# Two modulated attention layers with residual projections and split-fp32 matmuls

A Trainium2 kernel in Tile, and a series of changes to it. Each change is traced through the code, then its result is given.

The kernel runs a differential-attention layer A and a masked, biased attention layer B over 16 head groups, each with projections, gating and an output projection. Class `K` records its instructions on a `Plan`; `depend` derives edges from tile names and regions, `order` picks a sequence that respects edges and slots, and `issue` emits it. Fp32 products are formed from `F32R` high and low parts: ScalarE copies the high part, and VectorE or GpSimd subtracts to get the low part. Apart from the constants in `cst`, SBUF tiles come from one pool whose tags have the buffer counts in `BUFS`, or 2, while PSUM pools for projections (`pj`), general banks (`m`) and scores share the eight banks. `later` and `tick` delay the stages of one head group so that they interleave with the projections of the next.

## The inputs

The reference program's inputs, by name, type and shape:

~~~text
x: float32 [1, 512, 1024]
c: float32 [1, 1024]
ctx: float32 [1, 256, 1024]
c_ctx: float32 [1024]
mod_w: float32 [2, 1024, 3072]
mod_b: float32 [2, 3072]
norm_g: float32 [2, 1024]
a_w_in: float32 [1, 1024, 8192]
a_w_out: float32 [1, 2048, 1024]
a_qn_g: float32 [1, 64]
a_kn_g: float32 [1, 64]
a_lam: float32 [1, 4, 64]
a_subln_g: float32 [1, 128]
b_w_in: float32 [1, 1024, 8192]
b_w_out: float32 [1, 2048, 1024]
b_qn_g: float32 [1, 64]
b_kn_g: float32 [1, 64]
b_rpb: float32 [1, 32, 15, 31]
c_w_in: float32 [0, 1024, 6144]
c_conv_w: float32 [0, 4, 2048]
c_conv_b: float32 [0, 2048]
c_wq: float32 [0, 512, 4, 4]
c_wk: float32 [0, 512, 4, 4]
c_wv: float32 [0, 512, 4, 4]
c_gate_w: float32 [0, 2, 6144, 8]
c_gate_b: float32 [0, 2, 8]
c_mhn_g: float32 [0, 2048]
c_skip: float32 [0, 2048]
c_w_out: float32 [0, 2048, 1024]
~~~

## The kernel

This version passes the check below. Parts that the changes do not touch are left out, as marked.

~~~python
import math
from bisect import insort
from contextlib import ExitStack
from heapq import heappop, heappush
import concourse.bass as bass
import concourse.tile as tile
from concourse import mybir
from concourse.masks import make_identity
F32 = mybir.dt.float32
F32R = mybir.dt.float32r
AF = mybir.ActivationFunctionType
ALU = mybir.AluOpType
AX = mybir.AxisListType
PSUM = bass.MemoryType.PSUM
DRAM = bass.MemoryType.DRAM
P = 128
D = 1024
KT = 8
NG = 16
EPS = 1e-6
LAM_INIT = 0.8 - 0.6 * math.exp(-0.3 * 0)
BIG = 1e30
LATS = (1, 2)
def bc(ap, shape):
    return ap.broadcast_to(shape)
BUFS = dict(x8=2, wraw=2, whi=11, wlo=11, u=6, wT=4, qT=3, K=2, V=6, Z=5, ss=4, rs=4, nm=4,
            oT=1, y=1, yT=1, sq=1, t2=1, braw=1, tab=1, tab2=1)
LAG = dict(pw=2.5, pv=1.5, po=0.5, py=1.5, qka=2, qkb=3, b1=2, b2=1.5, b3=1, bo=0.5, by=3)
AT = dict(a0=8, a1=11, a2=11, a3=0, b0=6, b1=9, b2=9, b3=0, s0=5, s1=7, c0=2, c1=7, sa=0, cg=2, ch=9, c2=9, cv=1)
FILL_A, FILL_B = (0, 1, 2, 3, 5, 7, 9, 11, 13, 15, 16, 17), (2, 4, 6, 8, 10, 11, 12, 13)
START_DVE = (0,)
DIRECT = (0, 2, 3, 4)
MODTAG = ('bm', 'K', 'bm', 'K', 'wT', 'wT')
OPEN = 6
Y0 = 3
SC0 = 0
XL = 1
NEXT = ((1, 2), (0, 1, 2), (1, 2), (0, 1, 2))
U_ACT = ((0, 0), (2, 0))
X_POOL, W_POOL, STAT_POOL = (2, 5, 6, 7, 9, 10, 11), (0, 1, 2, 3), ()
POOL_A, POOL_B = (), (0, 2)
class Pool:
    def __init__(self, pool, rec, bufs=None, behind=()):
        self.pool, self.rec, self.bufs, self.behind, self.names = pool, rec, bufs, behind, set()
    def tile(self, shape, dtype, name, tag):
        bufs = self.bufs or BUFS.get(tag, 2)
        t = self.pool.tile(shape, dtype, name=name, tag=tag, bufs=bufs)
        self.rec.slots.append((t.name, (id(self), tag), bufs))
        self.names.add(t.name)
        for p in self.behind:
            self.rec.behind.setdefault(t.name, set()).update(p.names)
        return t
ENGINES = dict(tensor="PE", vector="DVE", scalar="ACT", gpsimd="POOL", sync="SP")
AFTER = {("PE", "DVE"): 196, ("PE", "ACT"): 197, ("DVE", "PE"): 205, ("ACT", "PE"): 200, ("ACT", "DVE"): 100, ("DVE", "ACT"): 130,
         ("ACT", "POOL"): 61, ("DVE", "POOL"): 155, ("POOL", "DVE"): 60, ("POOL", "ACT"): 60, ("DVE", "DVE"): 127,
         ("POOL", "POOL"): 96, ("ACT", "ACT"): 130, ("PE", "PE"): 0}
WINDOW = 3413
def is_ap(x):
    return hasattr(x, "start_partition")
class Op:
    def __init__(self, engine, name, f, args, kw):
        self.engine, self.f, self.args, self.kw = engine, f, args, kw
        out = kw["out"] if "out" in kw else args[0]
        self.writes = [out] + ([kw["accum_out"]] if "accum_out" in kw else [])
        self.reads = [x for x in args + tuple(kw.values()) if is_ap(x) and all(x is not w for w in self.writes)]
        self.cost = self.estimate(name)
    def estimate(self, name):
        out, reads, e = self.writes[0], self.reads, self.engine
        n = math.prod(out.shape[1:])
        psum = any(x.space == PSUM for x in [out] + reads)
        if e == "PE":
            half = 0.5 if reads[0].dtype == F32R and reads[0].shape[0] == 64 else 1
            return 2.5 + half * n * (1 if reads[0].dtype == F32R else 2 if name == "transpose" else 4) / 2.4 if n > 2 else 260
        if e == "ACT":
            return n / 1.2 + (51 if psum else 93) + 93 * (len(self.writes) - 1 + name.startswith("act") * (len(reads) - 1))
        if e == "DVE":
            if name == "tensor_reduce":
                return math.prod(reads[0].shape[1:]) / 0.96 + 66
            if name in ("tensor_scalar", "tensor_copy", "memset") and not psum:
                return n / 1.92 + 69 + 60 * (len(reads) - 1)
            return n / 0.96 + (129 if len(reads) > 2 else 69)
        if e == "POOL":
            if any(x == ALU.pow for x in self.args):
                return 300 + 165 * n
            return n * 0.83 + 36 if name == "memset" else n * 2.1 + 150
        return max(56, math.prod(out.shape) / 90)
class Rec:
    def __init__(self, plan, engine, real):
        self.plan, self.engine, self.real = plan, engine, real
    def __getattr__(self, name):
        def note(*a, **k):
            op = Op(self.engine, name, getattr(self.real, name), a, k)
            op.behind = self.plan.fence
            self.plan.ops.append(op)
        return note
class Plan:
    def __init__(self, tc):
        self.tc, self.ops, self.slots, self.fence, self.behind = tc, [], [], set(), {}
        for n, e in ENGINES.items():
            setattr(self, n, Rec(self, e, getattr(tc.nc, n)))
    def touching(self, tiles):
        names = {t.name for t in tiles}
        return {i for i, op in enumerate(self.ops) if any(x.name in names for x in op.writes + op.reads)}
    @staticmethod
    def region(x):
        dims = list(x.ap)
        if x.space == DRAM:
            return 0, 1, x.offset, x.offset + sum(s * (n - 1) for s, n in dims) + 1
        lo = x.offset % math.prod(x.tensor.shape[1:])
        hi = lo + 1 + sum(s * (n - 1) for s, n in dims[1:] if s > 0)
        lo += sum(s * (n - 1) for s, n in dims[1:] if s < 0)
        if x.space == PSUM:
            return 0, P, 0, 1
        p = x.start_partition
        p = p() if callable(p) else p
        return p, p + dims[0][1], lo, hi
    def depend(self):
        seen, by = {}, {}
        for i, op in enumerate(self.ops):
            op.after = set(op.behind)
            names = {x.name for x in op.writes + op.reads}
            for x in names:
                by.setdefault(x, []).append(i)
                for old in self.behind.get(x, ()):
                    op.after.update(by.get(old, ()))
            at = [(x, self.region(x), w) for w, xs in ((True, op.writes), (False, op.reads)) for x in xs]
            for x, r, w in at:
                for kind in (0, 1) if w or x.space == PSUM else (1,):
                    for q, j in seen.setdefault(x.name, ([], []))[kind]:
                        if (w or kind or self.ops[j].engine != op.engine) and r[0] < q[1] and q[0] < r[1] and r[2] < q[3] and q[2] < r[3]:
                            op.after.add(j)
            at = [(x.name, r, w) for x, r, w in at]
            for name, r, w in at:
                if w:
                    for kind in (0, 1):
                        seen[name][kind][:] = [(q, j) for q, j in seen[name][kind]
                                               if not (r[0] <= q[0] and q[1] <= r[1] and r[2] <= q[2] and q[3] <= r[3])]
            for name, r, w in at:
                seen[name][w].append((r, i))
            op.after.discard(i)
    def order(self):
        ops = self.ops
        self.depend()
        tag = {name: t for name, t, _ in self.slots}
# ... lines 145 to 161 left out
        def offer(i):
            op = ops[i]
            for x in op.tiles - held:
                t, k = tag[x], place[x] - bufs[tag[x]]
                if place[x] > taken[t] or k >= len(freed[t]):
                    stuck[t].append(i)
                    return
                if k >= 0:
                    op.ready = max(op.ready, freed[t][k])
            heappush(soon[op.engine], (op.ready, i))
        def again(t):
            again_, stuck[t] = stuck[t], []
            for i in again_:
                offer(i)
# ... lines 176 to 225 left out
    def issue(self):
        with self.tc.manual_schedule():
            for i in self.order():
                op = self.ops[i]
                op.f(*op.args, **op.kw)
class K:
    def __init__(self, tc, A):
        self.tc, self.nc, self.A = tc, Plan(tc), A
    def setup(self, es):
        tc, nc, A = self.tc, self.nc, self.A
        self.cst = es.enter_context(tc.tile_pool(name="cst", bufs=1))
        self.sb = Pool(es.enter_context(tc.tile_pool(name="sb", bufs=2)), nc)
        self.dr = es.enter_context(tc.tile_pool(name="dr", bufs=1, space=DRAM))
        self.pj = Pool(es.enter_context(tc.tile_pool(name="pj", bufs=2, space=PSUM)), nc, 2)
        c = self.cst
        self.yd = [self.dr.tile([8, P, 2, 2, 256], F32, name=f"yd{i}") for i in range(2)]
        self.ye = self.dr.tile([8, P, 2, 1, 256], F32, name="ye")
        self.h1d = self.dr.tile([2, P, KT, 256], F32, name="h1d")
        self.ident = c.tile([P, P], F32, name="ident")
        make_identity(tc.nc, self.ident)
        self.ones = c.tile([P, 1], F32, name="ones")
        nc.vector.memset(self.ones, 1.0)
        self.mhalf = c.tile([P, 16], F32, name="mhalf")
        nc.vector.memset(self.mhalf, -0.5)
    def load_vecs(self):
        nc, A = self.nc, self.A
        self.vecs = []
        for v in range(2):
            t = self.sb.tile([P, D], F32, name=f"cv{v}", tag="bm")
            nc.sync.dma_start(t, A["cvec"][v : v + 1, :].broadcast_to([P, D]))
            th = self.sb.tile([P, D], F32, name=f"cvt{v}", tag="wraw")
            nc.scalar.activation(th, t, AF.Tanh, scale=0.5)
            nc.vector.scalar_tensor_tensor(th, th, 1.0, t, ALU.add, ALU.mult)
            nc.vector.tensor_scalar(t, th, 0.5, None, ALU.mult)
            self.vecs.append(t)
    def mod_init(self):
        nc, A, c = self.nc, self.A, self.cst
        self.e, self.mb, self.ng = [], [], []
        for layer in range(2):
            mb = c.tile([P, 24], F32, name=f"mb{layer}")
            nc.sync.dma_start(mb, A["modb"][layer])
            ng = c.tile([P, KT], F32, name=f"ng{layer}")
            nc.sync.dma_start(ng, A["normg"][layer])
            self.mb.append(mb)
            self.ng.append(ng)
            self.e.append(c.tile([P, 24, 2], F32, name=f"e{layer}"))
    def mod_first(self):
        nc, A, c, sb = self.nc, self.A, self.cst, self.sb
        x = c.tile([P, KT, 2], F32, name="cT")
        nc.sync.dma_start(x, A["cvecT"])
        t = c.tile([P, KT, 2], F32, name="csT")
# ... lines 277 to 279 left out
        s = c.tile([P, KT, 4], F32R, name="cs")
# ... lines 281 to 283 left out
        both = c.tile([4, 2], F32, name="both")
        nc.vector.tensor_reduce(both, pick, AX.X, ALU.add)
        mb1 = c.tile([P, KT], F32, name="mbs")
        nc.vector.tensor_scalar(mb1, self.mb[0][:, 8:16], 1.0, None, ALU.add)
        self.a0, self.b0 = (c.tile([P, KT, 2], F32, name=f"mod0{i}") for i in "ab")
        m = 0
        for n in range(4):
            for part in (1, 0):
                direct = 2 * n + 1 - part in DIRECT
                both_ps = self.pm.tile([P, 512], F32, name="pmod", tag="m")
                ps = both_ps[0 : 2 if direct else 4, 0:256]
                pe = both_ps[:, 256:260].rearrange("p (i v) -> p i v", v=2)
                for q in range(2):
                    raw = sb.tile([P, 4, 256], F32, name="modw", tag=MODTAG[(4 * n + 2 * (1 - part) + q) % len(MODTAG)])
# ... lines 298 to 304 left out
                    for i in range(2):
                        if i:
                            hl = sb.tile([P, 2, 2, 256], F32R, name="mhl", tag="qT")
                            hi, lo = hl[:, 0], hl[:, 1]
                        else:
                            hi, lo = (sb.tile([P, 2, 256], F32R, name="mhl", tag="V") for _ in range(2))
# ... lines 311 to 318 left out
                row = sb.tile([4, 256], F32, name="erow", tag="yT")
# ... lines 320 to 331 left out
    def first_u(self, x, v, u, n, half):
        nc = self.nc
        hi, lo = (t[:, 2 * n : 2 * n + 2] for t in u)
        t = self.sb.tile([P, 2, 256], F32, name="ut", tag="pb")
        for k in range(2):
            a, b = (m[:, 2 * n + k, v : v + 1] for m in (self.a0, self.b0))
            if (half, k) in U_ACT:
                nc.scalar.activation(t[:, k], x[:, k], AF.Identity, bias=b, scale=a)
            else:
                nc.vector.tensor_scalar(t[:, k], x[:, k], a, b, ALU.mult, ALU.add)
        nc.scalar.copy(hi, t)
        nc.vector.tensor_tensor(lo, t, hi, ALU.subtract)
    def scaled(self, x, s, half):
        for n in range(4):
            eng = self.nc.gpsimd if 4 * half + n in X_POOL else self.nc.vector
            eng.tensor_tensor(x[n], x[n], s.unsqueeze(1).broadcast_to([P, 2, 256]), ALU.mult)
    def mod_chunk(self, layer, ch):
        nc, A = self.nc, self.A
        w = self.sb.tile([P, D], F32, name="modw", tag="wraw")
        nc.sync.dma_start(w, A["modw"][layer * 24 + ch - 16])
        for v in range(1 if layer == 1 and ch >= 16 else 2):
            junk = self.sb.tile([P, D], mybir.dt.bfloat16, name="mjunk", tag="pb")
            nc.vector.tensor_tensor_reduce(
                out=junk, in0=w, in1=self.vecs[v], op0=ALU.mult, op1=ALU.add,
                scale=1.0, scalar=0.0, accum_out=self.e[layer][:, ch, v : v + 1])
    def mod_finish(self, layer, v, part):
        nc, c = self.nc, self.cst
        s = slice(8 * part, 8 * part + 8)
        r = c.tile([P, KT], F32, name=f"mod{layer}_{v}_{part}")
        nc.vector.tensor_tensor(r, self.e[layer][:, s, v], self.mb[layer][:, s], ALU.add)
        if part == 1:
            nc.vector.scalar_tensor_tensor(r, r, 1.0, self.ng[layer], ALU.add, ALU.mult)
        return r
    def norm_stats(self, x, tag="qd", on_pool=False):
        nc, sb = self.nc, self.sb
        acc = sb.tile([P, 256], F32, name="nacc", tag="t1")
        part = sb.tile([P, 2, 256], F32, name="npart", tag="oT")
        nc.scalar.activation(part, x[0], AF.Square)
        for kp in range(1, 4):
            sq = sb.tile([P, 2, 256], F32, name="sq", tag="pb")
# ... lines 372 to 374 left out
        bank = self.pm.tile([P, 512], F32, name="ss", tag="m")
# ... lines 376 to 378 left out
        v = sb.tile([P, 2], F32, name="nv", tag="ss")
        nc.vector.tensor_scalar(v, ss, 1.0 / D, EPS, ALU.mult, ALU.add)
        r = sb.tile([P, 2], F32, name="nr", tag="rs")
# ... lines 382 to 384 left out
        s = sb.tile([P, 256], F32, name="ns", tag=tag)
        nc.scalar.copy(s, sp)
        return s
    def make_u(self, x, s, a, b):
        nc, sb = self.nc, self.sb
        hi, lo = (sb.tile([P, KT, 256], F32R, name="u" + n, tag="u") for n in ("hi", "lo"))
        us = [sb.tile([P, 4, 256], F32, name="uf", tag="wT") for _ in range(2)]
# ... lines 392 to 404 left out
    def split_w(self, src, n, shape, eng=None, tag="wraw"):
        nc, sb = self.nc, self.sb
        raw = sb.tile([P, n] + shape, F32, name="wraw", tag=tag)
        nc.sync.dma_start(raw, src)
        out = []
        for i in range(n):
            hi = sb.tile([P] + shape, F32R, name="whi", tag="whi")
            lo = sb.tile([P] + shape, F32R, name="wlo", tag="wlo")
            nc.scalar.copy(hi, raw[:, i])
            (eng or nc.vector).tensor_tensor(lo, raw[:, i], hi, ALU.subtract)
            out.append((hi, lo))
        return out
    def load_w(self, W, name, g, qs, eng=None):
        for q in qs:
            W += self.split_w(self.A[name][g, q], 2, [512], eng)
    def loads(self, Wn, W, layer, g, hs, on_pool):
        for q in range(4):
            n = g + (1 if q == 3 else 2)
            if hs == AT[layer + str(q)] and n < NG:
                self.load_w(W if q == 3 else Wn, "w" + layer, n, (q,), self.nc.gpsimd if q in on_pool else None)
    def project(self, o, W, u, j, kts, c=slice(0, 512)):
        nc = self.nc
        uh, ul = u
        ts = slice(j * P, j * P + P)
        for kt in kts:
            wh, wl = W[kt]
            a, b = wh[:, c], wl[:, c]
            nc.tensor.matmul(o, uh[:, kt, ts], a, start=(kt == 0), stop=False)
            nc.tensor.matmul(o, uh[:, kt, ts], b, start=False, stop=False)
            nc.tensor.matmul(o, ul[:, kt, ts], a, start=False, stop=(kt == KT - 1))
    def later(self, lag, fn, *args):
        self.due.append((self.now + lag, len(self.due), fn, args))
    def tick(self, step=0.5):
        self.now += step
        while True:
            ready = [d for d in self.due if d[0] <= self.now]
            if not ready:
                return
            d = min(ready, key=lambda d: d[:2])
            self.due.remove(d)
            d[2](*d[3])
    def drained(self, gen, fill, hs):
        while self.due:
            self.tick()
            if hs in fill:
                next(gen, None)
            self.tick()
            hs += 1
    def squares(self, x):
        sq = self.sb.tile([P, 2, P], F32, name="sqk", tag="sq")
        self.nc.scalar.activation(sq, x, AF.Square)
        return sq
    def rstd(self, sq):
        nc, sb = self.nc, self.sb
        ss = sb.tile([P, 4], F32, name="ssk", tag="ss")
        nc.vector.tensor_reduce(ss, sq.rearrange("p s (h d) -> p (s h) d", d=64), AX.X, ALU.add)
        nc.gpsimd.tensor_scalar(ss, ss, 1.0 / 64, EPS, ALU.mult, ALU.add)
        rs = sb.tile([P, 4], F32, name="rsk", tag="rs")
        nc.gpsimd.tensor_tensor(rs, ss, self.mhalf[:, 0:4], ALU.pow)
        return rs
    def put_q(self, t, rs, dst):
        self.nc.vector.tensor_tensor(
            dst, t.rearrange("p (h d) -> p h d", d=64).unsqueeze(2).broadcast_to([P, 2, 2, 64]),
            rs.unsqueeze(2).unsqueeze(3).broadcast_to([P, 2, 2, 64]), ALU.mult)
    def put_k(self, t, rs, dst):
        self.nc.vector.tensor_tensor(
            dst.rearrange("p (h d) -> p h d", d=64), t.rearrange("p (h d) -> p h d", d=64),
            rs.unsqueeze(2).broadcast_to([P, 2, 64]), ALU.mult)
    def q_transposed(self, qds):
        nc = self.nc
        pq = self.pm.tile([P, 2, 256], F32, name="pq", tag="m")
        for h in range(2):
            for j in range(2):
                nc.tensor.transpose(pq[:, h, j * P : j * P + P], qds[j][:, h].rearrange("p a d -> p (a d)"), self.ident)
        qT = self.sb.tile([P, 2, 2, 256], F32R, name="qT", tag="qT")
        nc.scalar.copy(qT[:, 0], pq)
        nc.vector.tensor_tensor(qT[:, 1], pq, qT[:, 0], ALU.subtract)
        return qT
    def qk_transposed(self, G, half, qds, ks):
        if qds:
            G["q"][half] = self.q_transposed(qds)
        self.k_transposed(ks, G["KS"], half)
    def k_transposed(self, ks, KS, half):
        nc = self.nc
        pk = self.pm.tile([P, 256], F32, name="pk", tag="m")
        for j in range(2):
            nc.tensor.transpose(pk[:, j * P : j * P + P], ks[j], self.ident)
        s = slice(half * 256, half * 256 + 256)
        nc.scalar.copy(KS[0:64, 0, s], pk[0:64])
        nc.scalar.copy(KS[64:128, 1, s], pk[64:128])
        nc.vector.tensor_tensor(KS[64:128, 0, s], pk[0:64], KS[0:64, 0, s], ALU.subtract)
        nc.vector.tensor_tensor(KS[0:64, 1, s], pk[64:128], KS[64:128, 1, s], ALU.subtract)
    def scaled_heads(self, t, rs, dst):
        self.nc.vector.tensor_tensor(dst.rearrange("p s (h d) -> p (s h) d", d=64), t.rearrange("p (s d) -> p s d", d=64),
                                     rs.unsqueeze(2).broadcast_to([P, 4, 64]), ALU.mult)
    def transposed(self, G, half, qks):
        nc = self.nc
        n = len(qks)
        pt = self.pm.tile([P, n, 256], F32, name="pqk", tag="m")
        for s in range(n):
            for j in range(2):
                nc.tensor.transpose(pt[:, s, j * P : j * P + P], qks[j][:, s] if n == 2 else qks[0][:, j], self.ident)
        out = [(G["KS"][:, :, half * 256 : half * 256 + 256], pt[:, n - 1])]
        if n == 2:
            G["q"][half] = self.sb.tile([P, 2, 256], F32R, name="qTn", tag="qT")
            out.append((G["q"][half], pt[:, 0]))
        for o, x in out:
            nc.scalar.copy(o[:, 0], x)
        for o, x in out:
            nc.vector.tensor_tensor(o[:, 1], x, o[:, 0], ALU.subtract)
    def gate_z(self, pz, dst, mul=None):
        nc = self.nc
        nc.vector.scalar_tensor_tensor(dst, dst, 1.0, pz, ALU.add, ALU.mult)
        if mul is not None:
            nc.gpsimd.tensor_tensor(dst, dst, mul, ALU.mult)
    def gained(self, out, x, g):
        o, i = (a.rearrange("p s (h d) -> p s h d", d=64) for a in (out, x))
        self.nc.vector.tensor_tensor(o, i, g.unsqueeze(2).broadcast_to([P, 2, 2, 64]), ALU.mult)
    def rope(self, ps, t):
        nc, sb = self.nc, self.sb
        v = ps[:, 0:256].rearrange("p (s h d) -> p s h d", s=2, h=2)
        t1 = sb.tile([P, 256], F32, name="t1", tag="t1")
        t2 = sb.tile([P, 256], F32, name="t2", tag="t2")
        sh = [P, 2, 2, 64]
        nc.vector.tensor_tensor(t1.rearrange("p (s h d) -> p s h d", s=2, h=2), v,
                                self.rc[:, t].unsqueeze(2).broadcast_to(sh), ALU.mult)
        for s in range(2):
            o, i = (a[:, s * P : s * P + P].rearrange("p (h t d) -> p h t d", h=2, t=2) for a in (t2, ps))
            w = self.rs_[:, t, s].rearrange("p (t d) -> p t d", t=2).unsqueeze(1).broadcast_to([P, 2, 2, 32])
            nc.vector.tensor_tensor(o, i[:, :, ::-1, :], w, ALU.mult)
        nc.gpsimd.tensor_tensor(t1, t1, t2, ALU.add)
        return t1
    def a_tables(self):
        nc, A, c, sb = self.nc, self.A, self.cst, self.sb
        tab = sb.tile([P, 2, 4, 2, 64], F32, name="tab", tag="tab")
# ... lines 540 to 542 left out
        g = sb.tile([P, 2, 128], F32, name="gq", tag="t1")
        gs = sb.tile([P, 2, 128], F32, name="gqs", tag="t2")
# ... lines 545 to 549 left out
        tab2 = sb.tile([P, 2, P], F32, name="tab2", tag="tab2")
# ... lines 551 to 555 left out
        lv = sb.tile([P, 4, 64], F32, name="lv", tag="sq")
        nc.sync.dma_start(lv, A["lam"].unsqueeze(0).broadcast_to([P, 4, 64]))
        lt = sb.tile([P, 2, 64], F32, name="lt", tag="kk")
        ls = c.tile([P, 2], F32, name="ls")
        nc.vector.tensor_tensor(lt, lv[:, 0:4:2], lv[:, 1:4:2], ALU.mult)
        nc.vector.tensor_reduce(ls, lt, AX.X, ALU.add)
        le = c.tile([P, 2], F32, name="le")
        nc.scalar.activation(le, ls, AF.Exp)
        self.nlam = c.tile([P, 1], F32, name="nlam")
        nc.vector.tensor_tensor(self.nlam, le[:, 1:2], le[:, 0:1], ALU.subtract)
        nc.vector.tensor_scalar(self.nlam, self.nlam, -LAM_INIT, None, ALU.add)
    def a_start(self, G):
        G.update(KS=self.sb.tile([P, 2, 768], F32R, name="KS", tag="K"), q={}, v={}, z={}, qk=[])
    def a_tile(self, G, half, j, ps):
        nc, sb = self.nc, self.sb
        if j == 0:
            G["v"][half] = sb.tile([P, 2, 2, P], F32R, name="V", tag="V")
            G["z"][half] = sb.tile([P, 2, P], F32, name="Z", tag="Z")
        V, Z = G["v"][half], G["z"][half]
        qk = ps[:, 0:256].rearrange("p (s c) -> p s c", s=2)
        sq = self.squares(qk)
        nc.scalar.copy(V[:, 0, j], ps[:, 256:384])
        nc.scalar.activation(Z[:, j], ps[:, 384:512], AF.Tanh, scale=0.5)
        rs = self.rstd(sq)
        if half == 0:
            t1 = sb.tile([P, 256], F32, name="t1", tag="t1")
            self.gained(t1.rearrange("p (s c) -> p s c", s=2), qk, self.gctx)
        else:
            t1 = self.rope(ps, (half - 1) * 2 + j)
        nc.vector.tensor_tensor(V[:, 1, j], ps[:, 256:384], V[:, 0, j], ALU.subtract)
        self.gate_z(ps[:, 384:512], Z[:, j], mul=self.subg)
        qk = sb.tile([P, 2, P], F32, name="qk", tag="qd")
        self.scaled_heads(t1, rs, qk)
        G["qk"].append(qk)
        if j == 1:
            qks, G["qk"] = G["qk"], []
            self.later(LAG['qka'], self.transposed, G, half, qks)
    def a_project(self, G, U, W):
        self.a_start(G)
        for half in range(3):
            for j in range(2):
                ps = self.pj.tile([P, 512], F32, name="pj", tag="pj")
                self.project(ps, W, U[half], j, range(0, 4))
                yield
                self.project(ps, W, U[half], j, range(4, 8))
                self.a_tile(G, half, j, ps)
                yield
    def a_scores(self, g, G, half, j):
        nc, sb = self.nc, self.sb
        KS, qT = G["KS"], G["q"][half]
        nk = 256 if half == 0 else 768
        if j == 0:
            G["wT"] = [sb.tile([P, 2, 2, 256], F32R, name="wTa", tag="wT") for _ in range(nk // 256)]
            G["l0sq"] = sb.tile([P, 2], F32, name="l0sq", tag="l0sq")
        l0sq = G["l0sq"]
        S = self.psS.tile([P, 2, 1024], F32, name="S", tag="S")
        for a, b in [(0, 256)] if half == 0 else [(0, 512), (512, 768)]:
            for i, (x, y) in enumerate(((0, 0), (0, 1), (1, 0))):
                for h in range(2):
                    r = slice(64 * h, 64 * h + 64)
                    nc.tensor.matmul(S[:, h, a:b], qT[r, x, j * P : j * P + P], KS[r, y, a:b], start=(i == 0), stop=(i == 2))
        nm = sb.tile([P, 2], F32, name="nm", tag="nm")
        nc.vector.tensor_reduce(nm, S[:, :, 0:nk], AX.X, ALU.max, negate=True)
        p = sb.tile([P, 2, nk], F32, name="pexp", tag="x8")
        l = sb.tile([P, 2], F32, name="l", tag="l")
        for h in range(2):
            nc.scalar.activation(p[:, h], S[:, h, 0:nk], AF.Exp, bias=nm[:, h : h + 1], accum_out=l[:, h : h + 1])
        r1 = sb.tile([P, 1], F32, name="r1", tag="r1")
        nc.vector.reciprocal(r1, l[:, 1:2])
        sc = sb.tile([P, 1], F32, name="sc", tag="sc")
        nc.vector.scalar_tensor_tensor(sc, l[:, 0:1], self.nlam, r1, ALU.mult, ALU.mult)
        nc.gpsimd.tensor_tensor(l0sq[:, j : j + 1], l[:, 0:1], l[:, 0:1], ALU.mult)
        nc.vector.scalar_tensor_tensor(p[:, 0], p[:, 1], sc, p[:, 0], ALU.mult, ALU.add)
        self.later(LAG['pw'], self.a_weights, g, G, half, j, p[:, 0], G["wT"], l0sq)
    def a_weights(self, g, G, half, j, p, wT, l0sq):
        nc = self.nc
        nt = 2 * len(wT)
        qs = slice(j * P, j * P + P)
        for b0 in range(0, nt, 4):
            nb = min(4, nt - b0)
            pw = self.pm.tile([P, 4, P], F32, name="pw", tag="m")
# ... lines 637 to 645 left out
    def a_values(self, g, G, half, wT, l0sq):
        nc, sb = self.nc, self.sb
        nt = 2 * len(wT)
        o = self.pm.tile([P, 256], F32, name="oT", tag="m")
# ... lines 650 to 655 left out
        oT = sb.tile([P, 256], F32, name="oTs", tag="oT")
        nc.scalar.copy(oT, o)
        self.later(LAG['po'], self.a_norm, g, G, half, oT, l0sq)
    def a_norm(self, g, G, half, oT, l0sq):
        nc, sb = self.nc, self.sb
        po = self.pm.tile([P, 2, P], F32, name="po", tag="m")
        for j in range(2):
            nc.tensor.transpose(po[:, j], oT[:, j * P : j * P + P], self.ident)
        ms = sb.tile([P, 2], F32, name="ms", tag="ms")
        y = sb.tile([P, 2, P], F32, name="y", tag="y")
# ... lines 666 to 673 left out
    def a_store(self, g, half, y):
        nc, sb = self.nc, self.sb
        py = self.pm.tile([P, 256], F32, name="py", tag="m")
        for j in range(2):
            nc.tensor.transpose(py[:, j * P : j * P + P], y[:, j], self.ident)
        if half < 2 and self.keep(0, g, py, slice(half * 256, half * 256 + 256)):
            return
        yT = sb.tile([P, 256], F32, name="yT", tag="yT")
        nc.scalar.copy(yT, py)
        y = self.yd[0][g // 2, :, g % 2, half] if half < 2 else self.ye[g // 2, :, g % 2, 0]
        nc.sync.dma_start(y, yT)
    def b_tables(self):
        nc, A, c, sb = self.nc, self.A, self.cst, self.sb
        g = sb.tile([P, 2, 128], F32, name="gqb", tag="t1")
        nc.sync.dma_start(g, A["bgain"].broadcast_to([P, 2, 128]))
        self.gb = sb.tile([P, 2, 64], F32, name="gb", tag="tab2")
        nc.vector.tensor_scalar(self.gb[:, 0], g[:, 0, 0:64], -0.125, None, ALU.mult)
        nc.vector.tensor_copy(self.gb[:, 1], g[:, 1, 0:64])
        self.mask = sb.tile([P, 3, 256], F32, name="mask", tag="tab")
        nc.sync.dma_start(self.mask, A["mask"])
        self.pp = []
        for i in range(2):
            t = sb.tile([P, 2, 704], F32, name=f"pp{i}", tag="x8")
# ... lines 697 to 699 left out
    def b_project(self, G, U, W):
        nc, sb = self.nc, self.sb
        KS = sb.tile([P, 2, 768], F32R, name="KSb", tag="K")
        G.update(KS=KS, q={}, v={}, z=[])
        for half in range(3):
            V = sb.tile([P, 2, 4, 64], F32R, name="Vb", tag="V")
            G["v"][half] = V
            if half == 0:
                ps = self.pj.tile([P, 2, 256], F32, name="pj", tag="pj")
# ... lines 709 to 714 left out
                t1 = sb.tile([P, 2, P], F32, name="t1", tag="t1")
                self.gained(t1, ps[:, :, 0:P], self.gb[:, 1:2].broadcast_to([P, 2, 64]))
                ks = []
                for j in range(2):
                    ks.append(sb.tile([P, P], F32, name="kk", tag="kk"))
# ... lines 720 to 724 left out
            for j in range(2):
                ps = self.pj.tile([P, 512], F32, name="pj", tag="pj")
# ... lines 727 to 732 left out
                if j == 0:
                    Z = sb.tile([P, 2, P], F32, name="Zb", tag="Z")
# ... lines 735 to 737 left out
                t1 = sb.tile([P, 256], F32, name="t1", tag="t1")
                self.gained(t1.rearrange("p (s c) -> p s c", s=2), qk, self.gb)
                qd = sb.tile([P, 2, 2, 64], F32, name="qd", tag="qd")
# ... lines 741 to 743 left out
                k = sb.tile([P, P], F32, name="kk", tag="kk")
# ... lines 745 to 750 left out
    def b_v_hi(self, ps, V):
        self.nc.scalar.copy(V[:, :, 0::3], ps.rearrange("p j (h d) -> p j h d", d=64))
    def b_v(self, ps, V):
        v = ps.rearrange("p j (h d) -> p j h d", d=64)
        self.nc.vector.tensor_tensor(V[:, :, 1:3], v, V[:, :, 0::3], ALU.subtract)
    def b_bias(self, g, h):
        nc, sb, A = self.nc, self.sb, self.A
        raw = sb.tile([P, 384], F32, name="braw", tag="braw")
        nc.sync.dma_start(raw, A["rpb"][2 * g + h])
        bm = sb.tile([P, 4, 256], F32, name="bm", tag="bm")
        for geo in range(3):
            o = 128 - 64 * geo
            nc.vector.tensor_tensor(bm[:, geo], self.mask[:, geo], raw[:, o : o + 256], ALU.subtract)
        nc.gpsimd.memset(bm[:, 3], 0.0)
        self.bm[h] = bm
    def b_scores(self, g, G, h):
        nc, sb = self.nc, self.sb
        KS, bm = G["KS"], self.bm[h]
        if h == 0:
            G["l"] = sb.tile([P, 4, 2], F32, name="lb", tag="lb")
            G["pair"] = sb.tile([P, 512], F32, name="pair", tag="oT")
        l = G["l"]
        pn = []
        for n in range(4):
            geo = (0, 1, 1, 2)[n]
            k0 = 256 + (0, 64, 192, 256)[n]
            S = self.psS.tile([P, 512], F32, name="Sb", tag="S")
# ... lines 778 to 783 left out
            nm = sb.tile([P, 1], F32, name="nmb", tag="nm")
# ... lines 785 to 789 left out
            else:
                p = sb.tile([P, 512], F32, name="pb", tag="pb")
# ... lines 792 to 797 left out
    def b_weights(self, pn, kts):
        nc, sb = self.nc, self.sb
        wts = []
        for kt in kts:
            ns = {0: (0, 1), 1: (0, 1, 2), 2: (1, 2, 3), 3: (2, 3)}.get(kt, (0, 1, 2, 3))
            pw = self.pm.tile([P, 512], F32, name="pwb", tag="m")
# ... lines 804 to 809 left out
            w = sb.tile([P, 2, 512], F32R, name="wTb", tag="wT")
# ... lines 811 to 815 left out
    def b_values(self, G, h, o, wts):
        for kt, w, c in wts:
            half = 0 if kt >= 4 else 1 + kt // 2
            V = G["v"][half][:, kt % 2, 2 * h : 2 * h + 2].rearrange("p a d -> p (a d)")
            for s in range(2):
                self.nc.tensor.matmul(o[:, c], V, w[:, s, c], start=(kt == 4 and s == 0), stop=(kt == 3 and s == 1))
    def b_first(self, g, G, h, pn):
        self.later(LAG['b2'], self.b_second, g, G, h, pn, self.b_weights(pn, (4, 5, 0)))
    def b_second(self, g, G, h, pn, w):
        o = self.pm.tile([P, 512], F32, name="oTb", tag="m")
        self.b_values(G, h, o, w)
        self.later(LAG['b3'], self.b_third, g, G, h, o, self.b_weights(pn, (1, 2, 3)))
    def b_third(self, g, G, h, o, w):
        nc, pair = self.nc, G["pair"]
        self.b_values(G, h, o, w)
        tmp = self.sb.tile([P, 512], F32, name="otmp", tag="pb")
        a, b = slice(h * 64, h * 64 + 64), slice(64 - h * 64, 128 - h * 64)
        nc.scalar.copy(tmp[a], o[b])
        nc.vector.tensor_tensor(pair[a], o[a], tmp[a], ALU.add)
        if h == 1:
            self.later(LAG['bo'], self.b_gate, g, G)
    def b_gate(self, g, G):
        nc, sb = self.nc, self.sb
        rl = sb.tile([P, 4, 2], F32, name="rl", tag="rl")
        nc.vector.reciprocal(rl, G["l"])
        nc.vector.tensor_scalar(rl, rl, 0.5, None, ALU.mult)
        po = self.pm.tile([P, 4, P], F32, name="pob", tag="m")
        for n in range(4):
            nc.tensor.transpose(po[:, n], G["pair"][:, n * P : n * P + P], self.ident)
        y = sb.tile([P, 4, P], F32, name="yb", tag="y")
# ... lines 846 to 850 left out
    def b_store(self, g, y):
        nc, sb = self.nc, self.sb
        py = self.pm.tile([P, 512], F32, name="pyb", tag="m")
        for n in range(4):
            nc.tensor.transpose(py[:, n * P : n * P + P], y[:, n], self.ident)
        if self.keep(1, g, py, slice(0, 512)):
            return
        yT = sb.tile([P, 2, 256], F32, name="yTb", tag="yT")
        nc.scalar.copy(yT, py.rearrange("p (i c) -> p i c", i=2))
        nc.sync.dma_start(self.yd[1][g // 2, :, g % 2], yT)
    def keep(self, layer, g, py, c):
        if g + 1 < NG:
            return False
        hi, lo = self.direct[layer]
        self.nc.scalar.copy(hi[:, c], py)
        self.nc.vector.tensor_tensor(lo[:, c], py, hi[:, c], ALU.subtract)
        self.kept += c.stop - c.start
        return True
    def out_proj(self, layer, halves, gates, places, xtag, xs, late=None):
# ... lines 870 to 873 left out
        def place(spec):
            for tag, what in spec:
                t = sb.tile([P, len(what), w], F32R, name="yhl", tag=tag)
                for k, ki in enumerate(what):
                    at[ki] = t, k
        def load_y(kt, m=2):
            raw = sb.tile([P, m, n, 256], F32, name="yraw", tag="wraw" if n == 2 else "V")
# ... lines 881 to 895 left out
        for half in halves:
            x = sb.tile([P, KT, 256], F32, name="xres", tag=xtag)
# ... lines 898 to 901 left out
            def more(kts):
                while any((kt, 1) not in at for kt in kts):
                    tag, m = late.pop(0)
                    place([(tag, rest[:m])])
                    del rest[:m]
# ... lines 907 to 910 left out
        for a, b in ((0, 8), (8, 16)) if late else ((0, 16),):
            while a and self.kept < 512:
                yield
            for d in range(KT):
                W = {}
# ... lines 916 to 921 left out
                o = self.pj.tile([P, w], F32, name="pjo", tag="pj")
# ... lines 923 to 940 left out
    def run(self):
# ... lines 942 to 944 left out
        def steps(gen, n=99):
            for _ in range(n):
                self.tick()
                done = next(gen, True)
                self.tick()
                if done:
                    break
        with ExitStack() as es:
# ... lines 953 to 956 left out
            U = [[sb.tile([P, KT, 256], F32R, name="ufirst", tag="u") for _ in range(2)] for _ in range(3)]
            xs = []
            def load_x(half):
                if half < 2:
                    t = sb.tile([P, KT, 256], F32, name="xin", tag="x8")
                    nc.sync.dma_start(t, A["xT"][half])
                    x = [t[:, 2 * k : 2 * k + 2] for k in range(4)]
                else:
                    t = [sb.tile([P, 4, 256], F32, name="xin", tag="wT") for _ in range(2)]
                    for k in range(2):
                        nc.sync.dma_start(t[k], A["xT"][half, :, 4 * k : 4 * k + 4])
                    x = [t[k // 2][:, 2 * (k % 2) : 2 * (k % 2) + 2] for k in range(4)]
                xs.append(x)
            chunks = [(0, c) for c in range(16, 24)] + [(1, c) for c in range(24)]
            G, W, Wn, ps = {}, [], [], []
            with tc.tile_pool(name="pm0", bufs=3, space=PSUM) as pm0, tc.tile_pool(name="ps0", bufs=3, space=PSUM) as ps0:
                self.pm = pm0 = Pool(pm0, nc, 3)
                ps0 = Pool(ps0, nc, 3)
                w_eng = lambda n: nc.gpsimd if n in W_POOL else None
                load_x(0)
# ... lines 977 to 990 left out
                for n in range(4):
                    for half in range(3):
# ... lines 993 to 997 left out
                        for j in range(2):
                            k = 2 * half + j
                            if n == 0:
                                pool, tag = (self.pj, "pj") if k < 2 else (self.pm, "m") if k == 5 else (ps0, "p0")
                                ps.append(pool.tile([P, 512], F32, name="pj", tag=tag) if k < OPEN else None)
                            if k < OPEN:
                                self.project(ps[2 * half + j], W, U[half], j, (2 * n, 2 * n + 1))
                    if n < 3:
                        self.load_w(W, "wa", 0, (n + 1,), w_eng(n + 1))
                nc.fence = {min(nc.touching([self.last_raw]))}
                self.a_tables()
                nc.fence = set()
                self.a_start(G)
                for t in range(6):
                    if t == 5 and OPEN == 5:
                        ps[5] = self.pj.tile([P, 512], F32, name="pj", tag="pj")
# ... lines 1014 to 1017 left out
            with tc.tile_pool(name="pmA", bufs=2, space=PSUM) as pmA, tc.tile_pool(name="psA", bufs=1, space=PSUM) as psS:
                self.pm = pmA = Pool(pmA, nc, 2, (pm0, ps0))
                psS0 = self.psS = Pool(psS, nc, 1, (pm0, ps0))
                self.load_w(Wn, "wa", 1, (0, 1, 2))
                for g in range(NG):
# ... lines 1023 to 1032 left out
                    for hs in range(12):
                        self.tick()
                        if hs % 2 == AT["sa"]:
                            self.a_scores(g, G, hs // 4, hs // 2 % 2)
                        self.loads(Wn, W, "a", g, hs, POOL_A)
                        if g == AT["cv"] and hs == 1:
                            self.load_vecs()
                        if chunks and (hs in (AT["c0"], AT["c1"]) and g >= AT["cg"] or hs == AT["c2"] and g >= AT["ch"]):
                            self.mod_chunk(*chunks.pop(0))
                        if Gn is not None or hs in FILL_A:
                            next(other, None)
                        self.tick()
                    G = Gn
# ... lines 1046 to 1052 left out
            self.pm = Pool(es.enter_context(tc.tile_pool(name="pm", bufs=3, space=PSUM)), nc, 3, (pmA, psS0))
            bm = [[self.mod_finish(1, v, part) for part in range(3 - v)] for v in range(2)]
            U, W, G = [], [], {}
            def next_u(half):
                x = R[half]
                m = bm[half == 0]
                U.append(self.make_u(x, self.norm_stats([x[:, 2 * k : 2 * k + 2] for k in range(4)]), m[1], m[0]))
            for half in range(2):
                next_u(half)
# ... lines 1062 to 1075 left out
            with tc.tile_pool(name="psB", bufs=3, space=PSUM) as psS:
                psS = self.psS = Pool(psS, nc, 3, (pmA, psS0))
                for g in range(NG):
# ... lines 1079 to 1082 left out
                    else:
                        Gn = None
                        self.kept = 0
                        late = [("V", 1)] * 2 + [("K", 3), ("V", 1), ("qT", 2)] + [("whi", 1), ("wlo", 1)] * 4
                        other = self.out_proj(1, (1, 2), bm[0][2:] * 2, self.early, "u", {}, late)
                    for hs in range(10):
                        self.tick()
                        if hs in (AT["s0"], AT["s1"]):
                            self.b_scores(g, G, int(hs == AT["s1"]))
                        self.loads(Wn, W, "b", g, hs, POOL_B)
                        if Gn is not None or hs in FILL_B:
                            next(other, None)
                        self.tick()
                    G = Gn
# ... lines 1097 to 1099 left out
def _host(inp):
# ... lines 1101 to 1108 left out
    def w_in(w, perm=None):
        if perm is not None:
            w = w.reshape(1024, 4, 32, 64)
            w = np.concatenate([w[:, :2][..., perm], w[:, 2:]], axis=1)
        w = w.reshape(4, 2, 128, 4, 16, 128).transpose(4, 0, 2, 1, 3, 5)
        return np.ascontiguousarray(w.reshape(16, 4, 128, 2, 512))
    def w_out(w):
        w = w.reshape(2, 2, 4, 128, 8, 128).transpose(4, 0, 3, 1, 2, 5)
        return np.ascontiguousarray(w)
    def swap(g):
        return g.reshape(2, 32)[::-1].reshape(64)
# ... lines 1120 to 1130 left out
    again = np.stack([np.stack([np.tile(aq, 2), np.tile(ak, 2)]), np.stack([np.tile(swap(aq), 2), np.tile(swap(ak), 2)])])
    bgain = np.stack([np.tile(a["b_qn_g"][0], 2), np.tile(a["b_kn_g"][0], 2)])[None]
# ... lines 1133 to 1168 left out
def kernel(**inputs):
# ... lines 1170 to 1174 left out
    A = {n: nc.dram_tensor(n, a.shape, mybir.dt.from_np(a.dtype), kind="ExternalInput").ap() for n, a in arrays.items()}
    A["out"] = nc.dram_tensor("out", (2, 128, 8, 256), F32, kind="ExternalOutput").ap()
# ... lines 1177 to 1183 left out
~~~

## The check

Each version is built for the chip and then run in the instruction-level simulator with its race detector on. The run must end, and the outputs must be finite and agree with the reference within bounds. A version can fail by a data race (a PSUM bank conflict among them), a semaphore race, a deadlock, NaN or inf, wrong values, a read of memory that it has not written, or a refusal by the build. The simulator fills memory that was never written with NaN and refuses most reads of bytes that still belong to an earlier tile. Tile gives a tile its slot at its first write; tiles of one tag take their slots in the order in which the code first writes them, while other ready work may be reordered; a deadlock over slots is found when the kernel is built.

## Change 1, to the kernel above

~~~diff
--- before.py
+++ after.py
@@ -584,12 +584,14 @@
             t1 = self.rope(ps, (half - 1) * 2 + j)
         nc.vector.tensor_tensor(V[:, 1, j], ps[:, 256:384], V[:, 0, j], ALU.subtract)
         self.gate_z(ps[:, 384:512], Z[:, j], mul=self.subg)
-        qk = sb.tile([P, 2, P], F32, name="qk", tag="qd")
-        self.scaled_heads(t1, rs, qk)
-        G["qk"].append(qk)
+        qd = sb.tile([P, 2, 2, 64], F32, name="qd", tag="qd")
+        self.put_q(t1[:, 0:128], rs[:, 0:2], qd)
+        k = sb.tile([P, P], F32, name="kk", tag="kk")
+        self.put_k(t1[:, 128:256], rs[:, 2:4], k)
+        G["qk"] += [qd, k]
         if j == 1:
-            qks, G["qk"] = G["qk"], []
-            self.later(LAG['qka'], self.transposed, G, half, qks)
+            qk, G["qk"] = G["qk"], []
+            self.later(LAG['qka'], self.qk_transposed, G, half, qk[0::2], qk[1::2])
     def a_project(self, G, U, W):
         self.a_start(G)
         for half in range(3):
@@ -608,12 +610,13 @@
             G["wT"] = [sb.tile([P, 2, 2, 256], F32R, name="wTa", tag="wT") for _ in range(nk // 256)]
             G["l0sq"] = sb.tile([P, 2], F32, name="l0sq", tag="l0sq")
         l0sq = G["l0sq"]
-        S = self.psS.tile([P, 2, 1024], F32, name="S", tag="S")
-        for a, b in [(0, 256)] if half == 0 else [(0, 512), (512, 768)]:
-            for i, (x, y) in enumerate(((0, 0), (0, 1), (1, 0))):
-                for h in range(2):
-                    r = slice(64 * h, 64 * h + 64)
-                    nc.tensor.matmul(S[:, h, a:b], qT[r, x, j * P : j * P + P], KS[r, y, a:b], start=(i == 0), stop=(i == 2))
+        S = self.psS.tile([P, 2, 768], F32, name="S", tag="S")
+        for h in range(2):
+            pieces = [(0, 256)] if half == 0 else [(0, 512), (512, 768)] if h == 0 else [(0, 256), (256, 768)]
+            for i in range(2):
+                for a, b in pieces:
+                    nc.tensor.matmul(S[:, h, a:b], qT[:, i, h, j * P : j * P + P], KS[:, h, a:b],
+                                     start=(i == 0), stop=(i == 1))
         nm = sb.tile([P, 2], F32, name="nm", tag="nm")
         nc.vector.tensor_reduce(nm, S[:, :, 0:nk], AX.X, ALU.max, negate=True)
         p = sb.tile([P, 2, nk], F32, name="pexp", tag="x8")
~~~

The change gives layer A's queries and keys the 128-rows-per-head layout of `put_q`, `put_k` and `qk_transposed`, and computes scores as two full-partition products into a narrower `S` tile of `[P, 2, 768]`. Two things are to be checked: whether every accumulation group in a bank of `S` is complete before another group's `start` there, and whether `qT[:, i, h]` and `KS[:, h]` pair matching heads and halves on all partitions.

`S` is 2 × 768 fp32 per partition, 1,536 columns in three banks of 512. Head 0's pieces `(0, 512)` and `(512, 768)` are bank 0 and the first half of bank 1. Head 1 starts at column 768, so `(0, 256)` is the second half of bank 1 and `(256, 768)` is bank 2. `h` is the outermost loop, so head 0's `stop` in bank 1 comes before head 1's `start`, and `depend` gives a PSUM tile one region, which keeps that order. The Trainium skill's PSUM page says `first_mm` clears bits, not data, so head 0's finished columns stay. For `half == 0` the heads use banks 0 and 1.

`put_q` duplicates each head, so rows 0-63 and 64-127 of `qT[:, i, h]` both hold head `h`, high part at `i` 0, low part at `i` 1. `k_transposed` stacks head 0's high part over its low part in `KS[:, 0]`, and head 1's low over high in `KS[:, 1]`. Each 128-row product thus adds q times both key parts of one head, and the two products sum to the score.

Verdict: it passes the check.

Result: the version passed the check.

## Change 2, on top of change 1

~~~diff
--- before.py
+++ after.py
@@ -40,15 +40,12 @@
 X_POOL, W_POOL, STAT_POOL = (2, 5, 6, 7, 9, 10, 11), (0, 1, 2, 3), ()
 POOL_A, POOL_B = (), (0, 2)
 class Pool:
-    def __init__(self, pool, rec, bufs=None, behind=()):
-        self.pool, self.rec, self.bufs, self.behind, self.names = pool, rec, bufs, behind, set()
+    def __init__(self, pool, rec, bufs=None):
+        self.pool, self.rec, self.bufs = pool, rec, bufs
     def tile(self, shape, dtype, name, tag):
         bufs = self.bufs or BUFS.get(tag, 2)
         t = self.pool.tile(shape, dtype, name=name, tag=tag, bufs=bufs)
         self.rec.slots.append((t.name, (id(self), tag), bufs))
-        self.names.add(t.name)
-        for p in self.behind:
-            self.rec.behind.setdefault(t.name, set()).update(p.names)
         return t
 ENGINES = dict(tensor="PE", vector="DVE", scalar="ACT", gpsimd="POOL", sync="SP")
 AFTER = {("PE", "DVE"): 196, ("PE", "ACT"): 197, ("DVE", "PE"): 205, ("ACT", "PE"): 200, ("ACT", "DVE"): 100, ("DVE", "ACT"): 130,
@@ -69,8 +66,7 @@
         n = math.prod(out.shape[1:])
         psum = any(x.space == PSUM for x in [out] + reads)
         if e == "PE":
-            half = 0.5 if reads[0].dtype == F32R and reads[0].shape[0] == 64 else 1
-            return 2.5 + half * n * (1 if reads[0].dtype == F32R else 2 if name == "transpose" else 4) / 2.4 if n > 2 else 260
+            return 2.5 + n * (1 if reads[0].dtype == F32R else 2 if name == "transpose" else 4) / 2.4 if n > 2 else 260
         if e == "ACT":
             return n / 1.2 + (51 if psum else 93) + 93 * (len(self.writes) - 1 + name.startswith("act") * (len(reads) - 1))
         if e == "DVE":
@@ -95,7 +91,7 @@
         return note
 class Plan:
     def __init__(self, tc):
-        self.tc, self.ops, self.slots, self.fence, self.behind = tc, [], [], set(), {}
+        self.tc, self.ops, self.slots, self.fence = tc, [], [], set()
         for n, e in ENGINES.items():
             setattr(self, n, Rec(self, e, getattr(tc.nc, n)))
     def touching(self, tiles):
@@ -115,14 +111,9 @@
         p = p() if callable(p) else p
         return p, p + dims[0][1], lo, hi
     def depend(self):
-        seen, by = {}, {}
+        seen = {}
         for i, op in enumerate(self.ops):
             op.after = set(op.behind)
-            names = {x.name for x in op.writes + op.reads}
-            for x in names:
-                by.setdefault(x, []).append(i)
-                for old in self.behind.get(x, ()):
-                    op.after.update(by.get(old, ()))
             at = [(x, self.region(x), w) for w, xs in ((True, op.writes), (False, op.reads)) for x in xs]
             for x, r, w in at:
                 for kind in (0, 1) if w or x.space == PSUM else (1,):
@@ -237,6 +228,7 @@
         self.sb = Pool(es.enter_context(tc.tile_pool(name="sb", bufs=2)), nc)
         self.dr = es.enter_context(tc.tile_pool(name="dr", bufs=1, space=DRAM))
         self.pj = Pool(es.enter_context(tc.tile_pool(name="pj", bufs=2, space=PSUM)), nc, 2)
+        self.pm = Pool(es.enter_context(tc.tile_pool(name="pm", bufs=3, space=PSUM)), nc, 3)
         c = self.cst
         self.yd = [self.dr.tile([8, P, 2, 2, 256], F32, name=f"yd{i}") for i in range(2)]
         self.ye = self.dr.tile([8, P, 2, 1, 256], F32, name="ye")
@@ -972,8 +964,7 @@
                 xs.append(x)
             chunks = [(0, c) for c in range(16, 24)] + [(1, c) for c in range(24)]
             G, W, Wn, ps = {}, [], [], []
-            with tc.tile_pool(name="pm0", bufs=3, space=PSUM) as pm0, tc.tile_pool(name="ps0", bufs=3, space=PSUM) as ps0:
-                self.pm = pm0 = Pool(pm0, nc, 3)
+            with tc.tile_pool(name="ps0", bufs=3, space=PSUM) as ps0:
                 ps0 = Pool(ps0, nc, 3)
                 w_eng = lambda n: nc.gpsimd if n in W_POOL else None
                 load_x(0)
@@ -1018,9 +1009,9 @@
                     self.tick(1)
                     self.a_tile(G, t // 2, t % 2, ps[t])
                     self.tick(1)
-            with tc.tile_pool(name="pmA", bufs=2, space=PSUM) as pmA, tc.tile_pool(name="psA", bufs=1, space=PSUM) as psS:
-                self.pm = pmA = Pool(pmA, nc, 2, (pm0, ps0))
-                psS0 = self.psS = Pool(psS, nc, 1, (pm0, ps0))
+                begun = nc.touching(ps[2:5])
+            with tc.tile_pool(name="psA", bufs=1, space=PSUM) as psS:
+                psS = self.psS = Pool(psS, nc, 1)
                 self.load_w(Wn, "wa", 1, (0, 1, 2))
                 for g in range(NG):
                     W, Wn = Wn, []
@@ -1036,7 +1027,9 @@
                     for hs in range(12):
                         self.tick()
                         if hs % 2 == AT["sa"]:
+                            nc.fence = begun if g == 0 and hs < 2 else set()
                             self.a_scores(g, G, hs // 4, hs // 2 % 2)
+                            nc.fence = set()
                         self.loads(Wn, W, "a", g, hs, POOL_A)
                         if g == AT["cv"] and hs == 1:
                             self.load_vecs()
@@ -1053,7 +1046,6 @@
                                                          ("K", [(k, 1) for k in range(14, 16)])], "x8", R)
                 steps(rest, 1)
                 steps(other)
-            self.pm = Pool(es.enter_context(tc.tile_pool(name="pm", bufs=3, space=PSUM)), nc, 3, (pmA, psS0))
             bm = [[self.mod_finish(1, v, part) for part in range(3 - v)] for v in range(2)]
             U, W, G = [], [], {}
             def next_u(half):
@@ -1077,7 +1069,7 @@
             Wn = []
             self.load_w(Wn, "wb", 1, (0, 1, 2))
             with tc.tile_pool(name="psB", bufs=3, space=PSUM) as psS:
-                psS = self.psS = Pool(psS, nc, 3, (pmA, psS0))
+                psS = self.psS = Pool(psS, nc, 3)
                 for g in range(NG):
                     W, Wn = Wn, []
                     if g + 1 < NG:
~~~

The change keeps one three-buffer `pm` pool for the whole kernel, drops the `behind` mechanism, fences the first `a_scores` with `begun`, and simplifies the PE cost estimate. Two things are to be checked: whether `nc.touching(ps[2:5])` covers every access to the banks that `S` takes over from `ps0`, and whether every `psB` tile is first written after the last access to `S` in `psA`.

`ps0` supplies one-bank tiles for `k` 2, 3 and 4; `k < 2` uses `pj` and `k == 5` uses `pm`. Banks are 2 + 3 + 3 = 8, and `S`, 2 × 768 fp32, needs three, so it takes those of `ps[2:5]`. `begun` is formed after all six `a_tile` calls and holds every projection into those three tiles and every read of them. `AT["sa"]` is 0, so the first `a_scores` runs at `g == 0`, `hs` 0, and `op.after = set(op.behind)` puts its matmuls behind them. Later `S` tiles reuse its one slot.

The last `S` is read by the `AF.Exp` activations at `g` 15, `hs` 10. The combine into `p[:, 0]` reads both results, and `a_weights` takes it into `pw`, due 2.5 later. The ticks of `hs` 10 and 11 add 1.5 and `steps(rest, 1)` adds 1, so this `pw` precedes `next_u` in the code. `norm_stats` writes `ss` in the same pool and tag `m`, whose tiles are first written in code order. `Sb` depends on `ss` through `make_u`, `U` and `KS`, so every `psB` tile follows the last read of `S`.

Verdict: it passes the check.

Result: the version passed the check.

## Change 3, on top of change 2

~~~diff
--- before.py
+++ after.py
@@ -66,7 +66,8 @@
         n = math.prod(out.shape[1:])
         psum = any(x.space == PSUM for x in [out] + reads)
         if e == "PE":
-            return 2.5 + n * (1 if reads[0].dtype == F32R else 2 if name == "transpose" else 4) / 2.4 if n > 2 else 260
+            half = 0.5 if reads[0].dtype == F32R and reads[0].shape[0] == 64 else 1
+            return 2.5 + half * n * (1 if reads[0].dtype == F32R else 2 if name == "transpose" else 4) / 2.4 if n > 2 else 260
         if e == "ACT":
             return n / 1.2 + (51 if psum else 93) + 93 * (len(self.writes) - 1 + name.startswith("act") * (len(reads) - 1))
         if e == "DVE":
@@ -486,24 +487,6 @@
         nc.scalar.copy(KS[64:128, 1, s], pk[64:128])
         nc.vector.tensor_tensor(KS[64:128, 0, s], pk[0:64], KS[0:64, 0, s], ALU.subtract)
         nc.vector.tensor_tensor(KS[0:64, 1, s], pk[64:128], KS[64:128, 1, s], ALU.subtract)
-    def scaled_heads(self, t, rs, dst):
-        self.nc.vector.tensor_tensor(dst.rearrange("p s (h d) -> p (s h) d", d=64), t.rearrange("p (s d) -> p s d", d=64),
-                                     rs.unsqueeze(2).broadcast_to([P, 4, 64]), ALU.mult)
-    def transposed(self, G, half, qks):
-        nc = self.nc
-        n = len(qks)
-        pt = self.pm.tile([P, n, 256], F32, name="pqk", tag="m")
-        for s in range(n):
-            for j in range(2):
-                nc.tensor.transpose(pt[:, s, j * P : j * P + P], qks[j][:, s] if n == 2 else qks[0][:, j], self.ident)
-        out = [(G["KS"][:, :, half * 256 : half * 256 + 256], pt[:, n - 1])]
-        if n == 2:
-            G["q"][half] = self.sb.tile([P, 2, 256], F32R, name="qTn", tag="qT")
-            out.append((G["q"][half], pt[:, 0]))
-        for o, x in out:
-            nc.scalar.copy(o[:, 0], x)
-        for o, x in out:
-            nc.vector.tensor_tensor(o[:, 1], x, o[:, 0], ALU.subtract)
     def gate_z(self, pz, dst, mul=None):
         nc = self.nc
         nc.vector.scalar_tensor_tensor(dst, dst, 1.0, pz, ALU.add, ALU.mult)
@@ -576,14 +559,26 @@
             t1 = self.rope(ps, (half - 1) * 2 + j)
         nc.vector.tensor_tensor(V[:, 1, j], ps[:, 256:384], V[:, 0, j], ALU.subtract)
         self.gate_z(ps[:, 384:512], Z[:, j], mul=self.subg)
-        qd = sb.tile([P, 2, 2, 64], F32, name="qd", tag="qd")
-        self.put_q(t1[:, 0:128], rs[:, 0:2], qd)
-        k = sb.tile([P, P], F32, name="kk", tag="kk")
-        self.put_k(t1[:, 128:256], rs[:, 2:4], k)
-        G["qk"] += [qd, k]
+        qk = sb.tile([P, 2, P], F32, name="qk", tag="qd")
+        nc.vector.tensor_tensor(qk.rearrange("p s (h d) -> p (s h) d", d=64), t1.rearrange("p (s d) -> p s d", d=64),
+                                rs.unsqueeze(2).broadcast_to([P, 4, 64]), ALU.mult)
+        G["qk"].append(qk)
         if j == 1:
-            qk, G["qk"] = G["qk"], []
-            self.later(LAG['qka'], self.qk_transposed, G, half, qk[0::2], qk[1::2])
+            qks, G["qk"] = G["qk"], []
+            self.later(LAG['qka'], self.a_transposed, G, half, qks)
+    def a_transposed(self, G, half, qks):
+        nc = self.nc
+        pt = self.pm.tile([P, 2, 256], F32, name="pqk", tag="m")
+        for s in range(2):
+            for j in range(2):
+                nc.tensor.transpose(pt[:, s, j * P : j * P + P], qks[j][:, s], self.ident)
+        qT = self.sb.tile([P, 2, 256], F32R, name="qTa", tag="qT")
+        k = G["KS"][:, :, half * 256 : half * 256 + 256]
+        nc.scalar.copy(qT[:, 0], pt[:, 0])
+        nc.scalar.copy(k[:, 0], pt[:, 1])
+        nc.vector.tensor_tensor(qT[:, 1], pt[:, 0], qT[:, 0], ALU.subtract)
+        nc.vector.tensor_tensor(k[:, 1], pt[:, 1], k[:, 0], ALU.subtract)
+        G["q"][half] = qT
     def a_project(self, G, U, W):
         self.a_start(G)
         for half in range(3):
@@ -603,12 +598,11 @@
             G["l0sq"] = sb.tile([P, 2], F32, name="l0sq", tag="l0sq")
         l0sq = G["l0sq"]
         S = self.psS.tile([P, 2, 768], F32, name="S", tag="S")
-        for h in range(2):
-            pieces = [(0, 256)] if half == 0 else [(0, 512), (512, 768)] if h == 0 else [(0, 256), (256, 768)]
-            for i in range(2):
-                for a, b in pieces:
-                    nc.tensor.matmul(S[:, h, a:b], qT[:, i, h, j * P : j * P + P], KS[:, h, a:b],
-                                     start=(i == 0), stop=(i == 1))
+        for pieces in [((0, 256), (0, 256))] if half == 0 else [((512, 768), (256, 768)), ((0, 512), (0, 256))]:
+            for i, (x, y) in enumerate(((0, 0), (0, 1), (1, 0))):
+                for h, (a, b) in enumerate(pieces):
+                    r = slice(64 * h, 64 * h + 64)
+                    nc.tensor.matmul(S[:, h, a:b], qT[r, x, j * P : j * P + P], KS[r, y, a:b], start=(i == 0), stop=(i == 2))
         nm = sb.tile([P, 2], F32, name="nm", tag="nm")
         nc.vector.tensor_reduce(nm, S[:, :, 0:nk], AX.X, ALU.max, negate=True)
         p = sb.tile([P, 2, nk], F32, name="pexp", tag="x8")
~~~

The change returns layer A to one transposed copy per head through a new `a_transposed`, with three 64-row score products per piece in the `[P, 2, 768]` tile `S`, and restores the half-cost estimate. Two things are to be checked: whether the order of `pieces` completes each group in a bank of `S` before another's `start` there, and whether `qT` and `KS` hold matching heads in rows `r`.

`S` has 1,536 columns in three banks of 512. For `half` 1, the first entry of `pieces` sends head 0 to columns 512-767, the first half of bank 1, and head 1 to 1024-1535, bank 2. The second sends head 0 to 0-511, bank 0, and head 1 to 768-1023, the second half of bank 1. In issue order head 0's `i == 2` in bank 1 precedes head 1's `start` there.

`a_transposed` leaves head 0 in rows 0-63 and head 1 in rows 64-127 of both `qT` and `KS`, high part at index 0, low at 1, so `r` pairs matching heads.

Those rows make the two bank 1 groups different row tiles, at partitions 0 and 64. Of this tile's matmuls, only head 1 into bank 2 and head 0 into bank 0 stand between them, both on PE. The Trainium skill's PSUM page says different row tiles cannot access one bank at the same time and software must synchronise them. `issue` gives queue order, which is no wait, so head 1's first write to bank 1 races head 0's last.

Verdict: it fails with a data race.

Result: the version failed with a data race.

~~~text
PsumBankConflict: PSUM bank conflict (core 0): PE WRITE(S_341) and the earlier PE WRITE(S_341) both use PSUM bank 6, partitions 0-31, and nothing orders them: the earlier instruction is PE instruction #347 and engine PE is only synchronized with PE instructions through #322. PSUM collision: two Tensor Engine matmuls from different row tiles (stationary operands at SBUF partitions 0 and 64, tiling mode 64x128) write the same PSUM bank quadrant (partitions 0-127 and 0-127) without ordering. The PE array runs different row tiles of one tiling mode concurrently; on trn2 this is NRT error 1004 (PSUM_COLLISION) at 4 or more fp32 columns per matmul and silently wrong sums at 1-2 columns. Order the two with a semaphore wait, or put them on different banks. (neuron-cc's scheduler fences such pairs, in a pass concourse does not run; Tile serializes the accesses to each PSUM bank.)
[cut]
~~~
